# A change to a kernel

A Trainium2 kernel in raw Bass. Each change is traced through the code before it is run; then its result is given, and at the end why.

## The inputs

From the reference program:

~~~python
D_MODEL = 1024
BATCH = 1
SEQ = 128
DEPTH = 2
DEC_BATCH = 1
DEC_SEQ = 256
PAST_LEN = 128
GRID_W = 64
N_EVEN = (DEPTH + 1) // 2
N_ODD = DEPTH // 2
D_A = D_MODEL // 2
D_B = D_MODEL - D_A
A_HEADS = 4
A_DK = D_A // A_HEADS
A_DV = D_A // A_HEADS
B_HEADS = 8
B_DH = D_B // B_HEADS
NA_ROWS = 8
NA_COLS = 16
CHUNK = 32
Q_BLOCK = 128
CONV_W = 3
D_FF = ((8 * D_MODEL // 3 + 127) // 128) * 128
N_MOD = 9
AB_IN = 5 * D_A + 3 * D_B
EPS = 1e-6
LB_MAX = 1.0 - 1e-4
kernel_name = "hybrid_hgrn2_natten_shortconv_diffusion_step"
_drawn_inputs = setup_inputs
def setup_inputs(seed: int = 0) -> dict:
    key = jax.random.key(seed)
    ks = jax.random.split(key, 24)
    D = D_MODEL
    def nrm(k, shape, s):
        return jax.random.normal(k, shape, jnp.float32) * s
    return {
        'x_prompt': nrm(ks[0], (BATCH, SEQ, D), 1.0),
        'x_sample': nrm(ks[1], (DEC_BATCH, DEC_SEQ, D), 1.0),
        'c': nrm(ks[2], (DEC_BATCH, D), 1.0),
        'state_hgrn': nrm(ks[3], (DEC_BATCH, N_EVEN, 2, A_HEADS, A_DK, A_DV), 0.5),
        'cache_k': nrm(ks[4], (DEC_BATCH, N_EVEN, B_HEADS, PAST_LEN, B_DH), 1.0),
        'cache_v': nrm(ks[5], (DEC_BATCH, N_EVEN, B_HEADS, PAST_LEN, B_DH), 1.0),
        'c_ctx': nrm(ks[6], (D,), 1.0),
        'mod_w': nrm(ks[7], (DEPTH, D, N_MOD * D), D ** -0.5),
        'mod_b': nrm(ks[8], (DEPTH, N_MOD * D), 0.02),
        'norm_pre': 1.0 + nrm(ks[9], (DEPTH, 3, D), 0.02),
        'norm_post': 1.0 + nrm(ks[10], (DEPTH, 3, D), 0.02),
        'ffn_w_in': nrm(ks[11], (DEPTH, 2, D, 2 * D_FF), D ** -0.5),
        'ffn_w_out': nrm(ks[12], (DEPTH, 2, D_FF, D), D_FF ** -0.5),
        'ab_w_in': nrm(ks[13], (N_EVEN, D, AB_IN), D ** -0.5),
        'ab_w_out': nrm(ks[14], (N_EVEN, D_A + D_B, D), (D_A + D_B) ** -0.5),
        'a_lb': nrm(ks[15], (N_EVEN, 2, D_A), 1.0),
        'a_gnorm': 1.0 + nrm(ks[16], (N_EVEN, A_DV), 0.02),
        'b_rpb': nrm(ks[17], (N_EVEN, B_HEADS, 2 * NA_ROWS - 1, 2 * NA_COLS - 1), 0.1),
        'cv_w_in': nrm(ks[18], (N_ODD, D, 3 * D), D ** -0.5),
        'cv_conv': nrm(ks[19], (N_ODD, CONV_W, D), CONV_W ** -0.5),
        'cv_w_out': nrm(ks[20], (N_ODD, D, D), D ** -0.5),
    }
def setup_inputs(seed=0):
    import zlib
    import numpy as np
    out = dict(_drawn_inputs(seed))
    spreads = {}
    factors = {'norm_post': 2.95, 'a_gnorm': 4.979, 'b_rpb': 5.025}
    for name, (base, spread) in spreads.items():
        noise = np.random.default_rng([zlib.crc32(name.encode()), seed]).standard_normal(out[name].shape)
        drawn = base * np.exp(spread * noise) if base else spread * noise
        out[name] = __import__('jax').numpy.asarray(drawn.astype(out[name].dtype))
    for name, factor in factors.items():
        out[name] = (out[name] * factor).astype(out[name].dtype)
    return out
~~~

## The kernel

This version passes the check below. Parts that the changes do not touch are left out, as marked.

~~~python
from contextlib import ExitStack
import numpy as np
import concourse.bass as bass
from concourse import mybir
P = 128
D_MODEL, SEQ, DEC_SEQ, DEPTH = 1024, 128, 256, 2
NT = SEQ + DEC_SEQ
GROUPS = ((0, SEQ), (SEQ, NT))
KD = D_MODEL // P
D_FF = 2816
KF = D_FF // P
D_A = D_MODEL // 2
HEADS_A, HEADS_B, DH = 4, 8, 64
AB_IN = 8 * D_A
GRID_W, NA_COLS, NA_ROWS, ROWS = 64, 16, 8, DEC_SEQ // 64
RPB_W, RPB_H = 2 * NA_COLS - 1, 2 * NA_ROWS - 1
TOKS = NT // P
UNITS = HEADS_A * TOKS
EPS = 1e-6
LB_MAX = 1.0 - 1e-4
LEVELS = 7
INNER = 5
BLK = 32
SIGMOIDS = (16,)
PADDED = NT + 3
RING = 6
SUM_COLS = 16
NEG = -1e30
F32 = mybir.dt.float32
F32R = mybir.dt.float32r
I32 = mybir.dt.int32
ALU = mybir.AluOpType
ACT = mybir.ActivationFunctionType
AX = mybir.AxisListType
PAR_MOD, PAR_PRE, PAR_POST, PAR_CONV, PAR_LB, PAR_GN, PAR_COND = 0, 144, 192, 240, 264, 272, 273
PAR_ROWS = 289
SUBLAYERS = (("ffn", 0), ("even", 0), ("ffn", 1), ("ffn", 2), ("odd", 0), ("ffn", 3))
HALF = (0.5, 1.0, 0.5, 0.5, 1.0, 0.5)
BETWEEN = ("modB", "modD", "modE", "modH", "modJ")
MOD_GROUPS = {"mod0": 2, "modA": 4, "modB": 1, "modC": 1, "modD": 1, "modF": 3, "modE": 1, "modG": 3, "modH": 1,
              "modJ": 1}
SUMMED = {0: "modA", 2: "modF", 3: "modG"}
SUMMED_OUT = (0, 1, 3, 4, 6, 7)
SUMMED_IN = 10
FOLD_IN = {10: 0, 18: 1}
FOLD_OUT = {3: 2, 9: 3}
def summed_slots(s):
    return 4 * MOD_GROUPS[SUMMED[s]] if s in SUMMED else 0
def summed_before(s):
    return sum(summed_slots(r) for r in range(s))
def turned_before(g):
    names = list(MOD_GROUPS)
    return sum(1 for n in names if n not in SUMMED.values() for at in range(first_group(n), first_group(n) + MOD_GROUPS[n])
               if at < g)
def first_group(st):
    names = list(MOD_GROUPS)
    return sum(MOD_GROUPS[n] for n in names[:names.index(st)])
OPEN_BANK = (7, 6, 4, 7)
MOD_BANK = {6: 6, 7: 5, 8: 6, 12: 6, 16: 6, 17: 6}
IN_SLOTS = {"ffn": 22, "even": 16, "odd": 12}
OUT_SLOTS = {"ffn": 12, "even": 4, "odd": 4}
def between(s):
    return first_group(BETWEEN[s - 1])
def constants():
    s = np.arange(P)[:, None] % BLK
    t = np.arange(BLK)[None, :]
    masks = np.zeros((P, INNER, BLK), np.int32)
    for lv in range(INNER):
        b = 1 << lv
        masks[:, lv] = (s // (2 * b) == t // (2 * b)) & (s // b != t // b)
    q = np.arange(P) % GRID_W
    c0 = np.clip(q - NA_COLS // 2, 0, GRID_W - NA_COLS)[:, None]
    k = np.arange(GRID_W)[None, :]
    window = np.where((k >= c0) & (k < c0 + NA_COLS), 0.0, NEG).astype(np.float32)
    order = np.concatenate([np.arange(64)[::-1], 64 + np.arange(64)[::-1]])
    return np.eye(P, dtype=np.float32), masks, window[order]
# ... lines 77 to 83 stand in the diff
            order += run(f"in{s}", 0, 2) + run(BETWEEN[s - 1], 0, 4)
        if kind == "even":
            order += run(f"in{s}", 2, 6) + run("modC", 0, 2) + run(f"in{s}", 6, 7) + run("modC", 2, 4)
            order += run(f"in{s}", 7, 16) + run(f"out{s}", 0, 4)
        elif s in SUMMED:
            order += run(f"in{s}", 2, 4)
            for q in range(SUMMED_IN):
                order += run(f"in{s}", 2 * q + 4, 2 * q + 6) if q < 9 else run(f"out{s}", 0, 2)
                order += run(SUMMED[s], q, q + 1)
            for n in range(10):
                order += run(f"out{s}", n + 2, n + 3)
                q = SUMMED_IN + SUMMED_OUT.index(n) if n in SUMMED_OUT else None
                order += run(SUMMED[s], q, q + 1) if q is not None and q < summed_slots(s) else []
        else:
            order += run(f"in{s}", 2, IN_SLOTS[kind]) + run(f"out{s}", 0, OUT_SLOTS[kind])
    return order
LAST_THREE = 9
def in_turn(st):
    return st[:3] == "out" and int(st[-1]) in SUMMED
def half_of(st, n, b):
    return 2 * LAST_THREE + 3 * b + n - LAST_THREE if in_turn(st) and n >= LAST_THREE else 2 * n + b
def slot_of(st, h):
    if in_turn(st) and h >= 2 * LAST_THREE:
        b, n = divmod(h - 2 * LAST_THREE, 3)
        return LAST_THREE + n, b
    return divmod(h, 2)
def plan():
    stages, freed, place, split, mod, summed = {}, [], {}, 0, 0, 0
    for st, n in ring_order():
        if st not in stages:
            stages[st] = dict(m=split, q=mod)
        place[st, n] = len(freed)
        if st in SUMMED.values():
            summed += 1
            freed.append(("sum", summed))
        elif st.startswith("mod"):
            mod += 1
            freed.append(("mod", mod))
        else:
            freed.append(("split", 2 * stages[st]["m"] + half_of(st, n, 1) + 1))
            split += 1
    for st in stages:
        stages[st]["n"] = sum(1 for at in place if at[0] == st)
    return stages, freed, place
def trunk(nc, x_prompt, x_sample, c, state_hgrn, cache_k, cache_v, c_ctx, mod_w, mod_b, norm_pre, norm_post,
          ffn_w_in, ffn_w_out, ab_w_in, ab_w_out, a_lb, a_gnorm, b_rpb, cv_w_in, cv_conv, cv_w_out,
          identity, level_masks, window_mask,
          y_prompt, y_sample, state_new, cache_k_new, cache_v_new):
    stages, freed, place = plan()
    ctx = ExitStack()
    with ctx:
        def sb(name, shape, dt=F32):
            return ctx.enter_context(nc.sbuf_tensor(name, shape, dt))
        def sem(name):
            return ctx.enter_context(nc.semaphore(name))
        X = sb("X", [P, KD, NT])
        RAW = sb("RAW", [P, RING, 8, 256])
        WH = sb("WH", [P, 4, 8, P], F32R)
        WL = sb("WL", [P, 4, 8, P], F32R)
        TT = sb("TT", [P, 4, NT])
        SQ = sb("SQ", [P, 2, NT])
        with nc.sbuf_tensor("BELOW_KPL", [P, 512], F32):
            with nc.sbuf_tensor("KPL", [P, 4, P], F32R) as KPL:
                pass
        SUMS = sb("SUMS", [P, 3 * NT])
        ACC, ROOT, RSTD = (SUMS[:, i * NT:(i + 1) * NT] for i in range(3))
        IDENT = sb("IDENT", [P, P])
        ONES = sb("ONES", [P, P])
        LMASK = sb("LMASK", [P, LEVELS * P], I32)[:, 0:INNER * BLK].rearrange("p (l t) -> p l t", l=INNER)
        WINDOW = sb("WINDOW", [P, GRID_W])
        PAR = sb("PAR", [P, NT])
        COND = sb("COND", [P, KD, 32])
        ROWS = sb("ROWS", [P, 256])
        RED = ROWS[:, :].rearrange("p (q n) -> p q n", q=16)
        MOD = sb("MOD", [P, 144, 2])
        CA = sb("CA", [P, 6, KD, 2])
# ... lines 160 to 291 left out
        def src_of(st, n):
            def cols(w, col, k0=0, k1=8):
                return w.rearrange("(k p) n -> p k n", p=P)[:, k0:k1, bass.ds(col, 256)]
            if st.startswith("mod"):
                t = 8 * first_group(st) + 2 * n if st != "mod0" else 8 * (n % 2) + 2 * (n // 2)
# ... lines 297 to 312 left out
        def split_act(e, st, jj, nk, i=0):
            yield_b = []
            p, uses = ring_at(st, jj)
            for b in range(2):
                def half(b=b, H=2 * stages[st]["m"] + half_of(st, jj, b)):
                    if b == 0:
                        e.wait_ge(raw_landed[p], (i + uses + 1) * 16)
                    e.wait_ge(half_used, i * 12 + (H + 1))
                    e.activation(WH[:, H % 4, 0:nk, :], RAW[:, p, 0:nk, b * P:(b + 1) * P],
                                 ACT.Copy).then_inc(half_hi, 1)
                yield_b.append(half)
            return yield_b
        def split_dve(e, st, jj, nk, i=0):
            out = []
            p, _ = ring_at(st, jj)
            for b in range(2):
                def half(b=b, H=2 * stages[st]["m"] + half_of(st, jj, b)):
                    k = H % 4
                    e.wait_ge(half_hi, i * 12 + (H + 1))
                    e.tensor_tensor(WL[:, k, 0:nk, :], RAW[:, p, 0:nk, b * P:(b + 1) * P],
                                    WH[:, k, 0:nk, :].bitcast(F32), ALU.subtract).then_inc(half_ready, 1)
                out.append(half)
            return out
# ... lines 336 to 350 left out
        def pe_half(e, st, jj, xh, xl, nk, out, first, last, i=0, steps=None):
            H = 2 * stages[st]["m"] + jj
            e.wait_ge(half_ready, i * 12 + (H + 1))
            k = H % 4
            for kk in steps or range(nk):
# ... lines 356 to 358 left out
            if not steps or steps[-1] == nk - 1:
                mm.then_inc(half_used, 1)
        def pe_four(e, st, outs, order, high_ready, ready, tail):
            H = 2 * stages[st]["m"]
            kh = [(H + b) % 4 for b in range(4)]
            for kk in order[:len(order) - tail]:
                first = kk == order[0]
# ... lines 366 to 378 left out
            for kk in order[len(order) - tail:]:
                high_ready(kk)
                ready(kk)
            for b in range(4):
                for kk in order[len(order) - tail:]:
                    last = kk == order[-1]
# ... lines 385 to 443 left out
        def _(sp):
# ... lines 445 to 462 left out
            for n in range(2 * TOKS):
                b, t = divmod(n, TOKS)
                half = slice(b * 512, (b + 1) * 512)
                sp.wait_ge(y_ready, n + 1)
                sp.dma_start([y_prompt[0][:, half], y_sample[0, 0:P, half], y_sample[0, P:2 * P, half]][t],
# ... lines 468 to 470 left out
        def _(pool):
# ... lines 472 to 475 left out
            def half_low(st):
                pool.wait_ge(half_ready, 2 * stages[st]["m"] + 3)
                split_dve(pool, st, 1, 8)[1]()
# ... lines 479 to 513 left out
                pool.tensor_copy(ATT[at, :, at], ATTD[at]).then_inc(att_near, 1)
            pool.wait_ge(st_ready, 4 * HEADS_A)
            for w in range(2):
                pool.dma_start(state_new[0, 0, w].rearrange("h k v -> k h v"),
                               (KFW, KBW)[w][:, :, 0:P]).then_inc(state_stored, 16)
            for s in range(2, 6):
                half_low(f"in{s}")
        @block.scalar
        def _(act):
            act.dma_start(IDENT[:], identity).then_inc(ident_landed, 16)
            rows = [(PAR_MOD, mod_b.rearrange("l (t p) -> (l t) p", p=P)),
                    (PAR_PRE, norm_pre.rearrange("l j (t p) -> (l j t) p", p=P)),
                    (PAR_POST, norm_post.rearrange("l j (t p) -> (l j t) p", p=P)),
                    (PAR_CONV, cv_conv.rearrange("o w (t p) -> (o w t) p", p=P)),
                    (PAR_LB, a_lb.rearrange("o w (t p) -> (o w t) p", p=P)),
                    (PAR_GN, a_gnorm),
                    (PAR_COND, c_ctx.rearrange("(t p) -> t p", p=P)),
                    (PAR_COND + 8, c[0].rearrange("(t p) -> t p", p=P))]
            n_par = 0
            for r0, src in rows:
                done, n = 0, src.shape[0]
                while done < n:
                    tile, at = divmod(r0 + done, P)
                    k = min(n - done, P - at)
                    act.dma_start(PS[at:at + k, tile, :], src[done:done + k, :]).then_inc(setup_landed, 16)
                    done += k
                    n_par += 1
            assert n_par == 10, n_par
            for t in range(TOKS):
                act.wait_ge(x_landed, 16 * TOKS)
                act.activation(XSQ[:, t, :], XS[:, t, :], ACT.Square,
                               accum_out=STAT[:, 4, t:t + 1]).then_inc(x_summed, 1)
            act.wait_ge(par_ready, 1)
            act.wait_ge(const_set, 1)
            act.activation(COND[:, :, 0:2], PAR[:, PAR_COND:PAR_COND + 16].rearrange("p (g k) -> p k g", g=2),
                           ACT.Silu).then_inc(cond_ready, 1)
            act.wait_ge(lb_step, 1)
            act.activation(LBT[:, 0, :], LBT[:, 1, :], ACT.Exp).then_inc(lb_step, 1)
            def mod_rows_out(g):
                B = bank[MOD_BANK[g]]
                act.wait_ge(mod_used, 4 * turned_before(g) + 4)
                act.wait_ge(mod_turned, turned_before(g))
                act.activation(ROWS[:], B[:, 0:256], ACT.Copy).then_inc(mod_rows, 1)
            def mod_cols_out(g):
                B = bank[MOD_BANK[g]]
                act.wait_ge(mod_turned, turned_before(g) + 1)
                act.activation(MOD[:, 8 * g:8 * g + 8, :].rearrange("p t g -> p (t g)"), B[:, 0:16],
                               ACT.Copy).then_inc(mod_cols, 1)
            def folded_out(s, k):
                g = first_group(SUMMED[s]) + k
                act.wait_ge(mod_folded, folds_before(s) + k + 1)
                act.activation(MOD[:, 8 * g:8 * g + 8, :].rearrange("p t g -> p (t g)"), fold_bank(k)[:, 0:16],
                               ACT.Copy).then_inc(mod_cols, 1)
            def root(src, at, when):
                act.wait_ge(*when)
                act.activation(STAT[:, at, :], src, ACT.Sqrt, bias=EPSC[:, 0:1],
                               scale=1.0 / D_MODEL).then_inc(root_done, 1)
            def open_rows_out(n):
                act.wait_ge(mod_used, 2 * n + 2)
                if n >= 2:
                    act.wait_ge(open_turned, n - 1)
                act.activation(ROWS[:, n % 2 * P:n % 2 * P + P], bank[OPEN_BANK[n]][:, 0:P], ACT.Copy).then_inc(open_rows, 1)
            def open_cols_out(n):
                act.wait_ge(open_turned, n + 1)
                act.activation(MOD[:, 0:16, :].rearrange("p (c t) g -> p c t g", c=2)[:, :, 2 * n:2 * n + 2, :],
                               bank[OPEN_BANK[n]][:, 0:8].rearrange("p (c t g) -> p c t g", c=2, t=2),
                               ACT.Copy).then_inc(open_cols, 1)
            def h_source(s, d):
                return h_home(s, d)
            def high_parts(s):
                if s:
                    if SUBLAYERS[s][0] == "ffn":
                        act.activation(STAT[:, 7, 0:1], EPSC[:], ACT.Silu)
                    act.wait_ge(coef_ready, 3 * s + 2)
                for d in range(KD):
                    if s == 0 and d % 2 == 0:
# ... lines 590 to 599 stand in the diff
                                           bias=MOD[:, 24 * s + d, g:g + 1], scale=CA[:, s, d, g:g + 1])
                    a.then_inc(h_hi, 1)
                    if s and d in range(1, 7):
                        act.wait_ge(h_ready, 8 * s + d - 1)
                        for g, (t0, t1) in enumerate(GROUPS):
                            a = act.activation(TT[:, 2 + d % 2, t0:t1], h_source(s, d)[:, t0:t1], ACT.Identity,
                                               bias=MOD[:, 24 * s + d, g:g + 1], scale=CA[:, s, d, g:g + 1])
                        a.then_inc(h_full, 1)
                    if s == 0 and d == 7:
                        act.activation(STAT[:, 7, 0:1], EPSC[:], ACT.Silu)
            def tile_squares(s, st, n, b, d):
                act.wait_ge(half_used, used(st, n, b))
                B = bank[4 + d % 4]
                o2, y2 = (ACC[:], RSTD[:]) if d == 0 else (SQ[:, d % 2, :], TT[:, 2 + d % 2, :])
                if d == 0 and s in SUMMED:
                    act.wait_ge(mod_reduced, summed_before(s) + SUMMED_IN)
                if d >= 3:
                    act.wait_ge(sq_added, 6 * s + d - 2)
                act.activation(o2, cols3(B), ACT.Square).then_inc(out_sq, 1)
                if d == 0:
                    act.wait_ge(coef_ready, 3 * s + 3)
                if s == 5 or d == 7:
                    return
                if d >= 3:
                    act.wait_ge(y_added, 6 * s + d - 2)
                for g, (t0, t1) in enumerate(GROUPS):
                    a = act.activation(y2[:, t0:t1], B[:, t0:t1], ACT.Square, scale=CC[:, s, d, g:g + 1])
                a.then_inc(out_sqy, 1)
            def tile_scaled(s, OUT, d):
                for g, (t0, t1) in enumerate(GROUPS):
                    a = act.activation(OUT[:, d, t0:t1], bank[4 + d % 4][:, t0:t1], ACT.Copy,
                                       scale=CC[:, s, d, g:g + 1])
                a.then_inc(out_done, 1)
            def out_tile(s, OUT, st, n, b, d):
                tile_squares(s, st, n, b, d)
                tile_scaled(s, OUT, d)
            def x_rows_out(n):
                act.wait_ge(x_rows, n + 1)
                act.activation(rows_of(n), bank[1 + n % 3][:], ACT.Copy).then_inc(x_copied, 1)
            def turnover(s, OUT, n):
                st = f"out{s}"
                nxt = ahead(act, split_act, s, "out", n)
                if s not in SUMMED:
                    out_tile(s, OUT, st, n, 0, 6)
                nxt[0]()
                tile_squares(s, st, n, 1, 7)
                if s == 5:
                    nxt[1]()
                    x_rows_out(0)
                    x_rows_out(1)
                    tile_scaled(s, OUT, 7)
                    root(sum_out(bank[0], 0), 0, (stat_done, 2 * s + 1))
                    for at in range(2, 2 * TOKS):
                        x_rows_out(at)
                    return
                root(sum_out(bank[0], 0), 0, (stat_done, 2 * s + 1))
                nxt[1]()
                root(STAT[:, 4, :], 5, (sum_step, 5 * (s + 1)))
                act.wait_ge(xy_done, 8 * s + 8)
                tile_scaled(s, OUT, 7)
                high_parts(s + 1)
            def ffn(s):
                f, st = SUBLAYERS[s][1], f"in{s}"
                def pair(i, j):
                    nxt = [split_act(act, st, j + 2 + q, 8, i) for q in range(2)] if j < 20 else \
                        [split_act(act, f"out{s}", q, 8) for q in range(2)]
                    base = 22 * f + j
                    for b in range(2):
                        nxt[0][b]()
                        act.wait_ge(half_used, i * 12 + used(st, j, b))
                        act.wait_ge(gated, i * 6 + (base + b + 1))
                        act.activation(TT[:, b, :], cols3(bank[b]), ACT.Silu).then_inc(silu_done, 1)
                    nxt[1][0]()
                    nxt[1][1]()
                    for b in range(2):
                        act.wait_ge(gated, i * 6 + (2 + base + b + 1))
# ... lines 676 to 682 left out
                for n in range(11):
                    nxt = ahead(act, split_act, s, "out", n)
# ... lines 685 to 696 left out
            def even(s):
                def proj(tau):
                    part, q = divmod(AB_ORDER[tau // 2] * 2 + tau % 2, 4)
                    if tau < 28:
                        halves_ahead = ahead(act, split_act, s, "in", tau // 2)
                    else:
                        halves_ahead = split_act(act, f"out{s}", tau // 2 - 14, 8)
# ... lines 704 to 845 left out
                for n in range(3):
                    for b in range(2):
                        ahead(act, split_act, s, "out", n)[b]()
                        out_tile(s, OUTM, f"out{s}", n, b, 2 * n + b)
                turnover(s, OUTM, 3)
            def odd(s):
                for tau in range(24):
                    if tau % 2 == 0:
                        for half in ahead(act, split_act, s, "in", tau // 2):
                            half()
# ... lines 856 to 873 left out
                for n in range(3):
                    for b in range(2):
                        ahead(act, split_act, s, "out", n)[b]()
# ... lines 877 to 887 left out
        def _(dve):
# ... lines 889 to 930 left out
            def mod_sums(s, q, steps):
# ... lines 932 to 934 left out
                if steps[0] == 0:
# ... lines 936 to 938 left out
                for kk in steps:
# ... lines 940 to 947 left out
                if steps[-1] == KD - 1:
# ... lines 949 to 1010 left out
            def turnover(s, OUT, n):
                if s not in SUMMED:
                    add_terms(s, 6, OUT)
                else:
                    split_dve(dve, f"in{s + 1}", 1, 8)[0]()
                if s < 5:
                    dve.wait_ge(out_sq, 8 * s + 8)
                    dve.tensor_tensor(TT[:, 1, :], X[:, 7, :], cols3(bank[7]), ALU.mult).then_inc(xy_done, 1)
                    if s not in SUMMED:
                        split_dve(dve, f"in{s + 1}", 1, 8)[0]()
# ... lines 1021 to 1061 left out
            def ffn(s):
                f, st = SUBLAYERS[s][1], f"in{s}"
                def pair(i, j):
                    nxt = [split_dve(dve, st, j + 2 + q, 8, i) for q in range(2)] if j < 20 else \
                        [split_dve(dve, f"out{s}", q, 8) for q in range(2)]
                    base = 22 * f + j
                    q = j // 2 - 1
                    mods = (lambda *steps: mod_sums(s, q, steps)) if s in SUMMED and q >= 0 else lambda *steps: None
# ... lines 1070 to 1091 left out
                for n in range(11):
                    nxt = ahead(dve, split_dve, s, "out", n)
# ... lines 1094 to 1106 left out
            def even(s):
                def proj(tau):
                    halves_ahead = ahead(dve, split_dve, s, "in", tau // 2)
# ... lines 1110 to 1211 left out
                for lv in range(LEVELS):
# ... lines 1213 to 1234 left out
                    if 1 <= lv <= 4:
                        split_dve(dve, f"in{s}", 14 + (lv - 1) // 2, 8)[(lv - 1) % 2]()
                for j in range(4):
                    split_dve(dve, f"out{s}", j // 2, 8)[j % 2]()
# ... lines 1239 to 1278 left out
                for n_ in range(3):
                    for b in range(2):
                        ahead(dve, split_dve, s, "out", n_)[b]()
                        add_terms(s, 2 * n_ + b, OUTM)
                turnover(s, OUTM, 3)
            def odd(s):
                for t in (CB, CG, U):
                    for at in (0, SEQ + 1, PADDED - 1):
                        x = dve.memset(t[:, :, at:at + 1], 0.0)
                x.then_inc(pads_set, 1)
                dve.wait_ge(pads_set, 1)
                def conv_lo(d):
                    dve.wait_ge(cat_hi, 8 + d + 1)
                    dve.wait_ge(conv_done, d + 1)
                    for g, (t0, t1) in enumerate(GROUPS):
                        x = dve.tensor_tensor(HL[:, d, t0:t1], CG[:, d, t0 + 1 + g:t1 + 1 + g],
                                              HH[:, d, t0:t1].bitcast(F32), ALU.subtract)
                    x.then_inc(cat_ready, 1)
                for tau in range(24):
                    if tau % 2 == 0:
                        for half in ahead(dve, split_dve, s, "in", tau // 2):
                            half()
                    if tau == 4:
                        coefficients(between(s))
                    if tau < 16:
                        continue
                    d = tau - 16
                    if d == 6:
                        conv_lo(0)
                        conv_lo(1)
                    if d == 7:
                        conv_lo(2)
                        conv_lo(3)
                        conv_lo(4)
                    dve.wait_ge(half_used, used(f"in{s}", tau // 2, tau % 2))
                    dve.wait_ge(proj_out, 32 + 8 + d + 1)
                    for g, (t0, t1) in enumerate(GROUPS):
                        x = dve.tensor_tensor(U[:, d % 2, t0 + 1 + g:t1 + 1 + g], bank[tau % 4][:, t0:t1],
                                              CG[:, d, t0 + 1 + g:t1 + 1 + g], ALU.mult)
                    x.then_inc(conv_step, 1)
                    dve.wait_ge(conv_step, 4 * d + 1)
                    if d:
                        dve.wait_ge(conv_done, d)
                    n = PADDED - 2
                    taps = [PAR[:, PAR_CONV + 8 * w + d:PAR_CONV + 8 * w + d + 1] for w in range(3)]
                    y = Y[:, 0:n]
                    dve.tensor_scalar(y, U[:, d % 2, 1:1 + n], taps[1], None, ALU.mult).then_inc(conv_step, 1)
                    for q, w in enumerate((0, 2)):
                        dve.wait_ge(conv_step, 4 * d + 2 + q)
                        dve.scalar_tensor_tensor(y, U[:, d % 2, w:w + n], taps[w], y, ALU.mult,
                                                 ALU.add).then_inc(conv_step, 1)
                    dve.wait_ge(conv_step, 4 * d + 4)
                    dve.wait_ge(proj_out, 32 + d + 1)
                    dve.tensor_tensor(CG[:, d, 1:1 + n], y, CB[:, d, 1:1 + n], ALU.mult).then_inc(conv_done, 1)
                for d in range(5, KD):
                    conv_lo(d)
                for n in range(3):
                    for b in range(2):
                        ahead(dve, split_dve, s, "out", n)[b]()
                        add_terms(s, 2 * n + b, OUTC)
                turnover(s, OUTC, 3)
            one_over(5, 1)
            for d in range(2):
                dve.wait_ge(x_set, d + 1)
                dve.wait_ge(row_bcast, 1)
                scaled(0, d)
            def open_coefficients(n):
                m = MOD[:, 0:16, :].rearrange("p (c t) g -> p c t g", c=2)[:, :, 2 * n:2 * n + 2, :]
                b = PAR[:, 0:16].rearrange("p (c t g) -> p c t g", c=2, g=1)[:, :, 2 * n:2 * n + 2, :]
                dve.wait_ge(open_cols, n + 1)
                for c in range(2):
                    x = dve.tensor_tensor(m[:, c], m[:, c], b[:, c].broadcast_to([P, 2, 2]), ALU.add)
                x.then_inc(open_biased, 1)
                dve.wait_ge(open_biased, n + 1)
                gain = PAR[:, PAR_PRE + 2 * n:PAR_PRE + 2 * n + 2].rearrange("p (t g) -> p t g", g=1).broadcast_to([P, 2, 2])
                dve.scalar_tensor_tensor(CA[:, 0, 2 * n:2 * n + 2, :], m[:, 1], 1.0, gain, ALU.add,
                                         ALU.mult).then_inc(open_ready, 1)
            dve.sem_inc(coef_step, 2)
# ... lines 1357 to 1369 stand in the diff
            for s in range(6):
                {"ffn": ffn, "even": even, "odd": odd}[SUBLAYERS[s][0]](s)
        @block.tensor
        def _(pe):
            pe.sem_inc(half_used, 4)
            pe.wait_ge(const_set, 1)
            pe.wait_ge(ident_landed, 16)
            pe.wait_ge(x_landed, 16 * TOKS)
            def x_turn(d0, d1):
                for d in range(d0, d1):
                    if d >= 4:
                        pe.wait_ge(x_set, d - 3)
                    for t in range(TOKS):
                        mm = pe.transpose(bank[1 + d % 4][:, t * P:(t + 1) * P], XS[:, t, d * P:(d + 1) * P], IDENT[:])
                    mm.then_inc(x_turned, 1)
            x_turn(0, 4)
            pe.wait_ge(setup_landed, 16 * 10)
            for t in range(3):
                n = min(P, PAR_ROWS - t * P)
                mm = pe.transpose(bank[0][:, t * P:t * P + n], PS[0:n, t, :], IDENT[0:n, 0:n])
            mm.then_inc(tp_done, 1)
            x_turn(4, KD)
            def mod_pair(st, n, steps=range(KD)):
                k = 4 * first_group(st) + n
                g, q = divmod(k, 4)
                (p0, uses0), (p1, uses1) = ring_at(st, n), ring_at(st, n + 1)
                if q == 0 and steps[0] == 0:
                    for earlier in range(g - 1, -1, -1):
                        if MOD_BANK.get(earlier) == MOD_BANK[g]:
                            pe.wait_ge(mod_cols, earlier + 1)
                            break
                pe.wait_ge(raw_landed[p0], 16 * (uses0 + 1))
                pe.wait_ge(raw_landed[p1], 16 * (uses1 + 1))
                at = (q // 2) * P
                for kk in steps:
                    for strip in range(4):
                        half = slice((strip % 2) * P, (strip % 2) * P + P)
                        mm = pe.matmul(bank[MOD_BANK[g]][32 * strip:32 * strip + 32, at:at + P], COND[:, kk, :],
                                       RAW[:, (p0, p1)[strip // 2], kk, half], start=(kk == 0), stop=(kk == KD - 1))
                if steps[-1] == KD - 1:
                    mm.then_inc(mod_used, 2)
            def mod_four(st, steps):
                g = first_group(st)
                slots = [ring_at(st, n) for n in range(4)]
                if steps[0] == 0:
                    for earlier in range(g - 1, -1, -1):
                        if MOD_BANK.get(earlier) == MOD_BANK[g]:
                            pe.wait_ge(mod_cols, earlier + 1)
                            break
                    for p, uses in slots:
                        pe.wait_ge(raw_landed[p], 16 * (uses + 1))
                for kk in steps:
                    for strip in range(4):
                        mm = pe.matmul(bank[MOD_BANK[g]][32 * strip:32 * strip + 32, 0:256], COND[:, kk, :],
                                       RAW[:, slots[strip][0], kk, :], start=(kk == 0), stop=(kk == KD - 1))
                if steps[-1] == KD - 1:
                    mm.then_inc(mod_used, 4)
            def open_piece(n):
                (p0, uses0), (p1, uses1) = ring_at("mod0", 2 * n), ring_at("mod0", 2 * n + 1)
                if n == 3:
                    pe.wait_ge(open_cols, 1)
                pe.wait_ge(raw_landed[p0], 16 * (uses0 + 1))
                pe.wait_ge(raw_landed[p1], 16 * (uses1 + 1))
                for kk in range(KD):
                    for strip in range(4):
                        half = slice((strip % 2) * P, (strip % 2) * P + P)
                        mm = pe.matmul(bank[OPEN_BANK[n]][32 * strip:32 * strip + 32, 0:P], COND[:, kk, :],
                                       RAW[:, (p0, p1)[strip // 2], kk, half], start=(kk == 0), stop=(kk == KD - 1))
                mm.then_inc(mod_used, 2)
            def open_turn(n):
                pick = IDENT[:].rearrange("p (q r) -> p q r", r=32)[:, :, 0:2]
                pe.wait_ge(open_rows, n + 1)
                pe.matmul(bank[OPEN_BANK[n]][:, 0:8].rearrange("p (q g) -> p q g", g=2),
                          ROWS[:, n % 2 * P:n % 2 * P + P], pick, start=True, stop=True).then_inc(open_turned, 1)
            def mod_turn(g):
                pick = IDENT[:].rearrange("p (q r) -> p q r", r=32)[:, :, 0:2]
                B = bank[MOD_BANK[g]]
                pe.wait_ge(mod_rows, turned_before(g) + 1)
                by_slot = g in [first_group(st) for st in BETWEEN]
                for h in range(2):
                    out = B[:, 0:16].rearrange("p (q h g) -> p h q g", q=4, h=2)[:, h] if by_slot else \
                        B[:, 8 * h:8 * h + 8].rearrange("p (q g) -> p q g", g=2)
                    mm = pe.matmul(out, ROWS[:, h * P:(h + 1) * P], pick, start=True, stop=True)
                mm.then_inc(mod_turned, 1)
            def fold(s, k):
                B = fold_bank(k)
                if k == 0:
                    pe.wait_ge(out_done, 4 + 8 * s)
                    if s == 0:
                        pe.wait_ge(open_cols, 4)
                        pe.wait_ge(fold_set, 1)
                elif k == 1:
                    pe.wait_ge(mod_cols, first_group(SUMMED[s]) + 1)
                else:
                    pe.wait_ge(gated, 2 + 22 * SUBLAYERS[s][1] + 22)
                pe.wait_ge(mod_reduced, summed_before(s) + 4 * k + 4)
                slots = RED[:, 4 * k:4 * k + 4, :].rearrange("p q (g h j) -> p q h g j", g=2, h=2)
                for strip in range(4):
                    mm = pe.matmul(B[32 * strip:32 * strip + 32, 0:16].rearrange("p (q h g) -> p q h g", q=4, h=2),
                                   FOLD[:], slots[:, :, :, :, strip], start=True, stop=True)
                mm.then_inc(mod_folded, 1)
            def sums(B, src, weights, columns, opens=False, closes=False):
                for t in range(TOKS):
                    for strip in range(4):
                        at = 32 * strip
                        mm = pe.matmul(B[at:at + 32, columns(t)], src[:, t * P + at:t * P + at + 32], weights(t),
                                       start=opens and t == 0, stop=closes and t == TOKS - 1)
                return mm
            def spread(B, at):
                for t in range(TOKS):
                    mm = pe.transpose(B[:, t * P:(t + 1) * P], STAT[:, at, t:t + 1].broadcast_to([P, P]), IDENT[:])
                mm.then_inc(row_bcast, 1)
            def first_four(s):
# ... lines 1483 to 1492 stand in the diff
                    if s == 0 and kk in (2, 4):
                        open_turn((kk + 2) // 2)
            def turned(src, n, base, signal):
                b, t = divmod(n, TOKS)
                for d in range(4):
                    mm = pe.transpose(bank[base + n % 3][:, d * P:(d + 1) * P], src[:, 4 * b + d, t * P:(t + 1) * P],
                                      IDENT[:])
                mm.then_inc(signal, 1)
            def one(t):
                return ONES[:, 0:SUM_COLS]
            def sum_at(t, k):
                return slice((2 * t + k) * SUM_COLS, (2 * t + k + 1) * SUM_COLS)
            def early_sums(s):
                pe.wait_ge(sq_added, 6 * s + 6)
                sums(bank[0], ACC, one, lambda t: sum_at(t, 0), opens=True)
                pe.wait_ge(y_added, 6 * s + 6)
                sums(bank[0], RSTD, one, lambda t: sum_at(t, 1))
                pe.wait_ge(xy_added, 6 * s + 6)
                sums(bank[1], ROOT, one, lambda t: sum_at(t, 0), opens=True)
            def last_turnover(s):
                ones = lambda t: ONES[:, 0:SUM_COLS]
                at = lambda t: slice(2 * t * SUM_COLS, (2 * t + 1) * SUM_COLS)
                pe.wait_ge(x_new, 40)
                for n in range(TOKS):
                    turned(X, n, 1, x_rows)
                pe.wait_ge(sq_added, 6 * s + 6)
                sums(bank[0], ACC, ones, at, opens=True)
                pe.wait_ge(out_sq, 8 * s + 8)
                sums(bank[0], SQ[:, 1, :], ones, at, closes=True).then_inc(stat_done, 1)
                pe.wait_ge(out_done, 4 + 8 * s + 7)
                for n in range(TOKS):
                    turned(OUTF, n, 4, out_rows)
                for n in range(TOKS, 2 * TOKS):
                    pe.wait_ge(x_copied, n - 2)
                    turned(X, n, 1, x_rows)
                    if n == TOKS:
                        pe.wait_ge(out_done, 4 + 8 * s + 8)
                    pe.wait_ge(y_ready, n - 2)
                    turned(OUTF, n, 4, out_rows)
            def turnover(s):
                if s == 5:
                    last_turnover(s)
                    return
                st, group = BETWEEN[s], lambda t: min(t, 1)
                if s not in SUMMED:
                    early_sums(s)
                pe.wait_ge(out_done, 4 + 8 * s + 7)
                mod_four(st, range(1))
                pe.wait_ge(out_sq, 8 * s + 8)
                sums(bank[0], SQ[:, 1, :], lambda t: W7[:, group(t), :, :].rearrange("p k n -> p (k n)"),
                     lambda t: slice(2 * t * SUM_COLS, 2 * (t + 1) * SUM_COLS), closes=True).then_inc(stat_done, 1)
                mod_four(st, range(1, 2))
                pe.wait_ge(xy_done, 8 * s + 8)
                sums(bank[1], TT[:, 1, :], lambda t: CC[:, s, 7, group(t):group(t) + 1].broadcast_to([P, SUM_COLS]),
                     lambda t: sum_at(t, 0), closes=True).then_inc(stat_done, 1)
                mod_four(st, range(2, 3))
                pe.wait_ge(rstd_done, 2 * s + 2)
                spread(bank[4], 1)
                mod_four(st, range(3, 4))
                pe.wait_ge(rstd_done, 2 * s + 3)
                spread(bank[5], 6)
                mod_four(st, range(4, KD))
            def ffn(s):
                f, st = SUBLAYERS[s][1], f"in{s}"
                def pair(i, j):
                    base = 22 * f + j
                    if j == 0:
                        pe.wait_ge(silu_done, base + 2)
                        pe.wait_ge(gated, base + 2)
                        first_four(s)
                        return
                    for b in range(2):
                        pe.wait_ge(silu_done, i * 6 + (base + b + 1))
                        pe_half(pe, st, 2 * j + b, hh, hl, 8, cols3(bank[b]), True, True, i)
                        if s and j == 2 and b == 0:
                            mod_turn(between(s))
                    for b in range(2):
# ... lines 1570 to 1575 left out
                def half(i, h):
                    j, b = slot_of(st, h)
                    r, t = j % 3, (2 * (j // 3) + b) % 4
                    if r == 0:
                        pe.wait_ge(out_done, i * 4 + (8 * s + 2 * (j // 3) + b + 1))
                    if b == 0:
                        pe.wait_ge(act_ready, 2 + 22 * f + min(8 * r + 8, KF))
                    if j == 3 and b == 1 and s in SUMMED:
                        pe.wait_ge(mod_cols, first_group(SUMMED[s]) + 2)
                    if h == 23 and s in SUMMED:
                        early_sums(s)
                    pe_half(pe, st, h, lambda kk: AH[:, 8 * r + kk, :], lambda kk: AL[:, 8 * r + kk, :], out_nk(st, j),
                            cols3(bank[4 + t]), r == 0, r == 2, i)
                    if b == 0 and s in SUMMED and j in FOLD_OUT and 4 * FOLD_OUT[j] < summed_slots(s):
                        fold(s, FOLD_OUT[j])
                if s in SUMMED:
                    for h in range(24):
                        half(0, h)
                    pe.wait_ge(mod_cols, between(s + 1))
                else:
                    with pe.Fori(0, 2) as i:
                        for h in range(12):
                            half(i, h)
                turnover(s)
            def out_four(s, order, ready, tail):
                pe.wait_ge(out_done, 8 * s + 4)
                return pe_four(pe, f"out{s}", [cols3(bank[4 + b]) for b in range(4)], order, ready, ready, tail)
# ... lines 1603 to 1608 left out
            def even(s):
                def proj(tau, steps=None):
                    if steps and steps[0]:
                        pe_half(pe, f"in{s}", tau, hh, hl, 8, cols3(ab_bank(tau)), True, True, steps=steps)
# ... lines 1613 to 1624 left out
                    if part not in (3, 7):
                        pe_half(pe, f"in{s}", tau, hh, hl, 8, cols3(ab_bank(tau)), True, True, steps=steps)
                        return
                    j = tau // 2
                    H = 2 * (stages[f"in{s}"]["m"] + j)
# ... lines 1630 to 1821 left out
                steps = out_four(s, (4, 5, 6, 7, 0, 1, 2, 3), cat_wait, 4)
                next(steps)
# ... lines 1824 to 1826 left out
                next(steps)
                head_spread(2)
                head_spread(3)
                for _ in steps:
# ... lines 1831 to 1876 left out
~~~

## The check

Each version is built for the chip and then run in the instruction-level simulator with its race detector on. The run must end, and the outputs must be finite and agree with the reference within bounds. A version can fail by a data race, a semaphore race, a deadlock, NaN or inf, wrong values, a read of memory that it has not written, or a refusal by the build. The simulator fills memory that was never written with NaN and refuses most reads of bytes that still belong to an earlier tile. The race detector takes semaphore waits and drains, with what follows from them, as order. Queue order serves between TensorE's matmuls and transposes, except in the row-tile case below; on another engine it does not order a compute instruction's write after an earlier compute instruction's read, whatever the distance. It also counts as data races, when nothing orders them, two engines on one PSUM bank and 32-partition quadrant, reads included; two matmuls from different row tiles of one tiling mode into one bank and quadrant; and two Pool instructions in which different Q7 cores both read or both write the same 16 partitions, the cores being counted from each operand's start partition. A wait on an engine's compute instruction covers its earlier compute instructions. Most reads of SBUF or PSUM bytes last written under another tensor's name are refused, padding included.

## Change 1, to the kernel above

~~~diff
--- before.py
+++ after.py
@@ -77,7 +77,7 @@
 def ring_order():
     def run(st, a, b):
         return [(st, n) for n in range(a, b)]
-    order = run("mod0", 0, 2) + run("in0", 0, 2) + run("mod0", 2, 8)
+    order = run("mod0", 0, 4) + run("in0", 0, 2) + run("mod0", 4, 8)
     for s in range(6):
         kind = SUBLAYERS[s][0]
         if s:
@@ -590,10 +590,10 @@
                         if d:
                             open_rows_out(d // 2)
                             open_cols_out(d // 2)
+                        for n in range(2) if d == 2 else ():
+                            for half in split_act(act, "in0", n, 8):
+                                half()
                         act.wait_ge(open_ready, d // 2 + 1)
-                    if s == 0 and d < 2:
-                        for half in split_act(act, "in0", d, 8):
-                            half()
                     act.wait_ge(h_scaled, 8 * s + d + 1)
                     for g, (t0, t1) in enumerate(GROUPS):
                         a = act.activation(HH[:, d, t0:t1], h_source(s, d)[:, t0:t1], ACT.Identity,
@@ -1357,13 +1357,14 @@
             dve.sem_inc(coef_ready, 2)
             dve.wait_ge(x_set, KD)
             for d in range(KD):
+                if d == 2:
+                    for n in range(2):
+                        for half in split_dve(dve, "in0", n, 8):
+                            half()
                 if d % 2 == 0:
                     open_coefficients(d // 2)
                     dve.wait_ge(open_ready, d // 2 + 1)
                 full(0, d)
-                if d < 2:
-                    for half in split_dve(dve, "in0", d, 8):
-                        half()
                 if 1 <= d < KD - 1:
                     scaled(0, d + 1)
                 low(0, d)
@@ -1483,10 +1484,10 @@
                 steps = pe_four(pe, f"in{s}", [cols3(bank[b]) for b in range(4)], range(KD),
                                 lambda kk: pe.wait_ge(h_hi, 8 * s + kk + 1),
                                 lambda kk: pe.wait_ge(h_ready, 8 * s + kk + 1), 1)
-                next(steps)
                 if s == 0:
                     open_piece(1)
                     open_turn(1)
+                next(steps)
                 for kk, _ in enumerate(steps, 1):
                     if s == 0 and kk in (1, 3):
                         open_piece((kk + 3) // 2)
~~~

### Trace

1. Hunks, in order.
 - `ring_order`: the opening becomes mod0 0-3, in0 0-1, mod0 4-7. It touches RAW slots, `raw_landed`, and the `freed` entries.
 - ACT `high_parts`: in0's four high-part splits move from d=0 and d=1 to d=2, after `open_cols_out(1)` and before the `open_ready` wait. It touches WH, `half_hi`, RAW.
 - DVE opening loop: the four low-part splits move from d=0,1 to the head of d=2, before `open_coefficients(1)`. It touches WL, `half_ready`.
 - PE `first_four`: `open_piece(1)` and `open_turn(1)` now precede the first `next(steps)`. It touches bank 6, ROWS, `mod_used`, `open_turned`.

2. Ring by hand, with RING = 6. Before: mod0 0,1 at places 0,1; in0 0,1 at 2,3; mod0 2..7 at 4..9. After: mod0 0..3 at 0..3; in0 0,1 at 4,5; mod0 4..7 at 6..9, in slots 0..3. Place 10 (in0 2) is in slot 4 and place 11 (in0 3) in slot 5. From place 10 on, slot numbers do not change because the opening still has ten entries.
 `freed` becomes mod 1, 2, 3, 4, split 2, split 4, mod 5, 6, 7, 8. The split entries come from `2 * m + half_of(st, n, 1) + 1`: n=0 gives 2 and n=1 gives 4. `stages["in0"]["m"]` is still 0.

3. Does any reuse overwrite a slot still being read? The loader body is left out; the plan implies that the fill of place p waits for entry p-6. Place 6 (mod0 4, slot 0) needs `mod_used` at 1 and place 7 needs 2. `open_piece(0)` adds 2 on its last matmul, so both open only after all its reads. Places 8 and 9 need 3 and 4, which `open_piece(1)` supplies as 4; it reads slots 2 and 3. The Trainium skill's TensorE page says that matmuls complete in program order, so the last increment covers the earlier matmuls. Place 10 needs `half_ready` 2 and place 11 needs 4. A DVE half follows the matching ACT half through `half_hi`, so neither RAW reader remains. The reuse is ordered.

4. Are landing counts right? `ring_at` gives slots 4 and 5 with uses 0 for in0 0 and 1, so ACT waits for 16. For mod0 2 and 3, slots 2 and 3 have uses 0 and PE waits for 16. `open_piece(2)` reads mod0 4 and 5, slots 0 and 1 with uses 1, and waits for 32. `open_piece(3)` reads slots 2 and 3, also at 32. Each second fill follows the release in step 3, which itself followed a wait for the first 16. No count can be met by a different load.

5. Can the loader's queue block an earlier need? Pieces 0 and 1 use only the first six fills, which no release gates. Piece 2 needs places 6 and 7, released by piece 0. Piece 3 needs places 8 and 9, released by piece 1. In0's slots gate only places 10 and 11. The old order made places 8 and 9 wait for in0's splits; the new one removes that dependence.

6. Deadlock on ACT, first trips. At d=0, `if d:` is false; it waits for `open_ready` 1 and `h_scaled` 1, then increments `h_hi`. At d=1 it needs `h_scaled` 2. DVE calls `scaled(0, 0)` and `scaled(0, 1)` before its loop. At d=2, `open_rows_out(1)` waits for `mod_used` 4 and `open_cols_out(1)` for `open_turned` 2.
 On PE, does `open_piece(1)` need anything from d=2? It needs `raw_landed` for slots 2 and 3 only; its `open_cols` wait applies only for n == 3. `open_turn(1)` waits for `open_rows` 2, which ACT gives at d=2 before asking for `open_turned`. The handshake advances: piece, rows, turn, columns.

7. What if `next(steps)` had stayed ahead? It would need in0's `half_ready`, which now follows ACT's wait for `open_turned` 2, and a cycle would result. The fourth hunk puts piece and turn first, so that cycle does not exist. After the turn, PE meets `next(steps)`: ACT splits at d=2, DVE answers with `half_ready` 1..4, and `h_hi` 1 is already there.

8. DVE against ACT at d=2. DVE first waits for `half_hi` 1..4. ACT reaches those splits after `open_cols_out(1)`, with no wait for `open_ready` 2 before them, since that line comes after. ACT's `half_used` waits ask for 1..4, met by `pe.sem_inc(half_used, 4)`. Its raw waits concern first fills. DVE then enters `open_coefficients(1)` with `open_cols` 2 and raises `open_ready` to 2, which frees ACT.
 ACT at d=2 also needs `h_scaled` 3. DVE's d=1 trip calls `scaled(0, 2)`, before it blocks. DVE's d=0 and d=1 calls to `low` rest on `h_hi`, given by ACT's d=0 and d=1. The bodies of `full`, `scaled` and `low` are left out; nothing printed makes them need in0's halves.

9. Middle trips on PE. `enumerate(steps, 1)` still begins after one `next`, so piece 2 comes at kk 1, turn 2 at 2, piece 3 at 3, turn 3 at 4. At kk 1, PE has needed the early channels only. ACT at d=4 needs `mod_used` 6 from piece 2 and then `open_turned` 3 from turn 2, both before PE asks for the channels of d=4. At d=6, piece 3 and turn 3 play the same part before the last channels. `open_piece(3)` reuses bank 7 behind `open_cols` 1. These trips make progress.

10. PSUM: does the earlier `open_piece(1)` meet anyone in bank 6? `OPEN_BANK[1]` is 6. `x_turn` writes banks 1..4 and the parameter transposes write bank 0; the four split outputs use banks 0..3. ACT reads bank 6 only after `mod_used` 4, PE rewrites its columns 0:8 after `open_rows` 2, and ACT reads these after `open_turned` 2. The opening statistics broadcast is among the lines left out, so its bank is not visible. A broadcast living in bank 6 would still be read by later `scaled` calls, which the former position did not wait out either; the one remaining doubt is the early reads there, by `scaled(0, 0)` and `scaled(0, 1)`.
 Row tiles: `COND[:, kk, :]` spans all 128 contraction rows, and strips choose output quadrants, so no different row tiles arise.

11. ROWS and MOD. Piece 1 uses `ROWS[:, 128:256]`, while piece 0 used the first half. `open_rows_out(2)`, which returns to the first half, waits for `open_turned` 1. MOD entries 2n and 2n+1 of each chunk go ACT, DVE, ACT through `open_cols` and `open_ready`; the splits between touch only WH, WL and RAW.

12. WH and WL. H is 0..3 with k equal to H, now written later than before in each engine's program order, so every wait that stood ahead of the old writes still stands ahead of them. PE reads WH after `half_hi` and WL after `half_ready`, both still awaited in its four-output routine (part of its loop is left out). Later `in0` 2 splits need `half_used` above 4, which first_four's completion gives. Pool's printed `half_low` calls begin at s=2, so none reads in0's count.

13. Legality and build. `for n in range(2) if d == 2 else ():` parses as a loop over the conditional expression and sits under `s == 0 and d % 2 == 0`. `n` has no later use in the printed part of `high_parts`. No operand shape changes, and each split still occurs once per engine. Arithmetic is the same, with one start per group.

14. Weighing. The printed waits form an acyclic order, the ring releases match their readers, and the values are those of the passing code. The riskiest new access is `open_piece(1)` in bank 6 and RAW slots 2 and 3 ahead of the first in0 matmuls; its inputs close by `pe.wait_ge(raw_landed[p0], 16 * (uses0 + 1))` and its p1 twin, and the bank handshake by `pe.wait_ge(open_rows, n + 1)`. A hidden early use of bank 6 is the residual risk. The forecast is a pass.

Verdict before the run: it passes the check (chance of passing: 88 in 100).

### Result

The version passed the check. It also gave the right result on a Trainium2 chip.

## Why change 1 passed

A near version deadlocked:

~~~text
DeadlockException: Deadlock detected!
simulate(): machine quiescent with 47 timeline(s) still parked — deadlock:
  core 0 I-3121: parked on SemWait { wait: SyncWait { sync_type: semaphore, id: 110, ant_name: Some("half_hi"), wait_mode: sem_ge_imm, wait_value: Some(1), wait_reg: None }, receive_overhead_ns: 7 }
  core 0 I-557: parked on SemWait { wait: SyncWait { sync_type: semaphore, id: 146, ant_name: Some("h_ready"), wait_mode: sem_ge_imm, wait_value: Some(8), wait_reg: None }, receive_overhead_ns: 8 }
[cut]
~~~

From that version to this one:

~~~diff
--- before.py
+++ after.py
@@ -591,9 +591,8 @@
                             open_rows_out(d // 2)
                             open_cols_out(d // 2)
-                        act.wait_ge(open_ready, d // 2 + 1)
-                    if s == 0 and d == 2:
-                        for n in range(2):
+                        for n in range(2) if d == 2 else ():
                             for half in split_act(act, "in0", n, 8):
                                 half()
+                        act.wait_ge(open_ready, d // 2 + 1)
                     act.wait_ge(h_scaled, 8 * s + d + 1)
                     for g, (t0, t1) in enumerate(GROUPS):
~~~

The easiest place to break is channel 2. DVE now runs `split_dve(dve, "in0", n, 8)` before `open_coefficients(1)`, and each half begins with `e.wait_ge(half_hi, ...)`, values 1 to 4. `open_ready` 2 comes only from `open_coefficients(1)`. So ACT must issue its `split_act` halves before it asks for `open_ready` 2. The order that keeps this is `half()` first and `act.wait_ge(open_ready, d // 2 + 1)` after it. ACT's own needs there are met elsewhere: `mod_used` 4 and `open_turned` 2 from PE, whose `open_piece(1)` and `open_turn(1)` precede `next(steps)`, `raw_landed` from first fills, which no release gates, and `half_used` from `pe.sem_inc(half_used, 4)`.

The near version put that wait before the splits. ACT then waited for `open_ready` 2 and DVE for `half_hi` 1, each behind the other. The message shows a timeline parked on `half_hi` value 1, likely DVE's first low half. The ACT wait is not in the visible part of the message, and the parked `h_ready` value 8 is likely a consequence. Only the position of this wait differs between the versions.

The rule comes from the code, with the message in support: each engine's waits are met in its own program order, so two engines must not each hold back the increment the other awaits.

The trace in hindsight. The forecast was right. Step 8 decided it: ACT reaches the splits "with no wait for `open_ready` 2 before them", which is exactly the near version's difference. Step 7 examined a different possible cycle, through PE; that variant is not run.

The recount agrees: places 10 and 11 take slots 4 and 5, and pieces 0 and 1 bring `mod_used` to 4.

Step 3 rests on the left-out loader, step 8 on the left-out bodies of `full`, `scaled` and `low`, and step 10's broadcast bank on lines not printed. The simulator's pass settles the bank 6 doubt for its race detector; the separate chip run gave the right result.

To carry over. When work that one engine starts and another finishes is moved across a handshake between the same two engines, list both engines' waits and increments in program order, and check that each increment precedes any wait that depends on the other engine having passed it.
